# A change to a kernel

A Trainium2 kernel in raw Bass. Each change is traced through the code before it is run; then its result is given, and at the end why.

## The inputs

From the reference program:

~~~python
D_MODEL = 1024
BATCH = 1
SEQ = 256
DEPTH = 2
GMLP_GROUPS = 8
GMLP_GROUP_DIM = 64
GMLP_WIDTH = GMLP_GROUPS * GMLP_GROUP_DIM
CHUNK = 128
MLA_HEADS = 8
QK_NOPE_DIM = 64
QK_ROPE_DIM = 32
V_HEAD_DIM = 64
Q_LORA_RANK = 384
KV_LORA_RANK = 256
QK_HEAD_DIM = QK_NOPE_DIM + QK_ROPE_DIM
MLA_WIDTH = MLA_HEADS * V_HEAD_DIM
ROPE_THETA = 10000.0
Q_BLOCK = 128
IN_SPLITS = (
    GMLP_WIDTH,
    2 * GMLP_WIDTH,
    2 * GMLP_WIDTH + Q_LORA_RANK,
    2 * GMLP_WIDTH + Q_LORA_RANK + KV_LORA_RANK,
    2 * GMLP_WIDTH + Q_LORA_RANK + KV_LORA_RANK + QK_ROPE_DIM,
    2 * GMLP_WIDTH + Q_LORA_RANK + KV_LORA_RANK + QK_ROPE_DIM + D_MODEL,
)
IN_TOTAL = 2 * GMLP_WIDTH + Q_LORA_RANK + KV_LORA_RANK + QK_ROPE_DIM + 2 * D_MODEL
DENSE_FF = 2752
N_EXPERTS = 8
TOP_K = 2
EXPERT_FF = 3584
MOE_BLOCK = 128
N_DENSE = (DEPTH + 1) // 2
N_MOE = DEPTH // 2
EPS = 1e-6
kernel_name = "hybrid_gmlp_mla_moe_block"
_drawn_inputs = setup_inputs
def setup_inputs(seed: int = 0) -> dict:
    key = jax.random.key(seed)
    ks = iter(jax.random.split(key, 32))
    L, D = DEPTH, D_MODEL
    def nrm(shape, scale):
        return jax.random.normal(next(ks), shape, jnp.float32) * scale
    return {
        "x": nrm((BATCH, SEQ, D), 1.0),
        "c": nrm((BATCH, D), 1.0),
        "positions": jnp.broadcast_to(jnp.arange(SEQ, dtype=jnp.int32)[None, :], (BATCH, SEQ)),
        "ada_w": nrm((L, D, 6 * D), D ** -0.5),
        "ada_b": nrm((L, 6 * D), 0.02),
        "norm_mix_pre": 1.0 + nrm((L, D), 0.05),
        "norm_mix_post": 1.0 + nrm((L, D), 0.05),
        "norm_ffn_pre": 1.0 + nrm((L, D), 0.05),
        "norm_ffn_post": 1.0 + nrm((L, D), 0.05),
        "w_in": nrm((L, D, IN_TOTAL), D ** -0.5),
        "gmlp_ln_g": 1.0 + nrm((L, GMLP_WIDTH), 0.05),
        "gmlp_ln_b": nrm((L, GMLP_WIDTH), 0.02),
        "gmlp_ws": nrm((L, GMLP_GROUPS, CHUNK, CHUNK), CHUNK ** -0.5),
        "gmlp_bs": 1.0 + nrm((L, GMLP_GROUPS, CHUNK), 0.02),
        "mla_q_norm": 1.0 + nrm((L, Q_LORA_RANK), 0.05),
        "mla_w_uq": nrm((L, Q_LORA_RANK, MLA_HEADS * QK_HEAD_DIM), Q_LORA_RANK ** -0.5),
        "mla_kv_norm": 1.0 + nrm((L, KV_LORA_RANK), 0.05),
        "mla_w_ukv": nrm((L, KV_LORA_RANK, MLA_HEADS * (QK_NOPE_DIM + V_HEAD_DIM)), KV_LORA_RANK ** -0.5),
        "w_branch_a": nrm((L, GMLP_WIDTH, D), GMLP_WIDTH ** -0.5),
        "w_branch_b": nrm((L, MLA_WIDTH, D), MLA_WIDTH ** -0.5),
        "w_out": nrm((L, D, D), D ** -0.5),
        "ffn_w_gate": nrm((N_DENSE, D, DENSE_FF), D ** -0.5),
        "ffn_w_up": nrm((N_DENSE, D, DENSE_FF), D ** -0.5),
        "ffn_w_down": nrm((N_DENSE, DENSE_FF, D), DENSE_FF ** -0.5),
        "moe_router": nrm((N_MOE, D, N_EXPERTS), D ** -0.5),
        "moe_router_bias": nrm((N_MOE, N_EXPERTS), 0.01),
        "moe_w1": nrm((N_MOE, N_EXPERTS, D, EXPERT_FF), D ** -0.5),
        "moe_w3": nrm((N_MOE, N_EXPERTS, D, EXPERT_FF), D ** -0.5),
        "moe_w2": nrm((N_MOE, N_EXPERTS, EXPERT_FF, D), EXPERT_FF ** -0.5),
    }
def setup_inputs(seed=0):
    import zlib
    import numpy as np
    out = dict(_drawn_inputs(seed))
    spreads = {}
    factors = {'mla_q_norm': 5.888, 'gmlp_ln_b': 2.67}
    for name, (base, spread) in spreads.items():
        noise = np.random.default_rng([zlib.crc32(name.encode()), seed]).standard_normal(out[name].shape)
        drawn = base * np.exp(spread * noise) if base else spread * noise
        out[name] = __import__('jax').numpy.asarray(drawn.astype(out[name].dtype))
    for name, factor in factors.items():
        out[name] = (out[name] * factor).astype(out[name].dtype)
    return out
~~~

## The kernel

This version passes the check below. Parts that the changes do not touch are left out, as marked.

~~~python
import itertools
from contextlib import ExitStack
import numpy as np
import concourse.bass as bass
from concourse import mybir
P = 128
D = 1024
SEQ = 256
T = SEQ // P
K = D // P
L = 2
GROUPS, GDIM = 8, 64
GW = GROUPS * GDIM
HEADS, NOPE, ROPE, VD = 8, 64, 32, 64
QKD = NOPE + ROPE
QR, KVR = 384, 256
# ... lines 17 to 29 left out
EXPERTS = 8
# ... lines 31 to 35 left out
CH = 2048
NRAW, NHIGH = 9, 5
# ... lines 38 to 43 left out
PLACES = ONCE_AT + 4
RETURN = 58
PER_ITEM = 6 * NG
PAIRED = 64
LAST_PAIR = EXPERTS * PER_ITEM - 2
# ... lines 49 to 94 left out
        at = FF_SIZES[:j].count(w)
# ... lines 96 to 113 left out
        for a, (_, _, at) in enumerate(ADA_AT):
# ... lines 115 to 118 left out
STREAM = stream()
RAW_OF = {(kind, n, q): r for r, (kind, n, q) in enumerate(STREAM)}
NR = len(STREAM)
# ... lines 122 to 124 left out
def raw_ring():
    out, free, fills, last = [], [(0, slot) for slot in range(NRAW)], [0] * PLACES, [None] * PLACES
    def fill(slot, r, by):
        out.append((slot, fills[by], last[slot], by))
        last[slot] = r
# ... lines 130 to 141 left out
    at = {slot: n for n, slot in free}
    pairs = [(max(at[a], at[b]), a, b) for a, b in PAIRS]
    for c in range(PAIRED, ITEMS * PER_ITEM, 2):
# ... lines 145 to 150 left out
        fill(a, NR + c, a)
        fill(b, NR + c + 1, b if c == LAST_PAIR else a)
    return out
RING = raw_ring()
LAST_IN = [max(r for r, place in enumerate(RING) if place[0] == slot) for slot in range(PLACES)]
def paired(c):
    return c >= PAIRED and c != LAST_PAIR
GATES = [(l, v) for l, v in ADA if v in (G_M, G_F)]
def spot(kind, g, half=1):
    if kind == "w2":
# ... lines 161 to 164 left out
def item_order():
    out = []
    for g in range(NG):
        out += [(spot(kind, g, 0), kind, g) for kind in ("ua", "ub")]
        if g:
            out.append((spot("w2", g - 1, 0), "w2", g - 1))
# ... lines 171 to 176 stand in the diff
UNITS_ALL = EXPERTS * NG
TINY = EXPERTS - 1
TINY_CAP = P // 4
SMALL_ITEMS = (0, 5, TINY, 6)
LARGE_ITEMS = tuple(range(1, LARGE))
# ... lines 182 to 184 left out
    out, at = [], [0, 0]
# ... lines 186 to 195 left out
SMALL = [i in SMALL_ITEMS for i, _ in UNITS]
# ... lines 197 to 207 left out
ROWS_OUT = {}
for _n in range(UNITS_ALL):
    if _n in FINISH_AT:
        ROWS_OUT[FINISH_AT[_n]] = 16 * (len(ROWS_OUT) + 1)
    if _n == CLEAR_AT:
        ROWS_OUT[END] = 16 * (len(ROWS_OUT) + 1)
ALL_ROWS = max(ROWS_OUT.values())
# ... lines 215 to 218 left out
def unit_chunk(n, kind, half):
    if kind == "w2":
        n += 1
    return max(6 * n - 2, 0) + {"ua": 0, "ub": 2, "w2": 4 if n < UNITS_ALL else 0}[kind] + half
# ... lines 223 to 240 left out
CQ_BANK, KR_BANK, V_BANK, U_BANK = (0, 5), (1, 6), (2, 3), (4, 7)
# ... lines 242 to 251 left out
def build(nc, A, out):
    with ExitStack() as ctx:
        def sb(name, shape, dt=f32):
            return ctx.enter_context(nc.sbuf_tensor(name, shape, dt))
        def sem(name):
            return ctx.enter_context(nc.semaphore(name))
# ... lines 258 to 267 left out
        r4 = sb("r4", [P, 4 * 512])
        r57 = sb("r57", [P, CH])
        r5, r7 = r57[:, 0:D], r57[:, D:CH]
# ... lines 271 to 284 left out
        AB = sb("scale_shift", [P, 2 * L, 2, K])
        ident = sb("ident", [P, P])
        ones = sb("ones", [P, P])
        before = sb("before", [P, P])
# ... lines 289 to 296 left out
        ms, rstd = sb("mean_sq", [P, 4]), sb("rstd", [P, 4])
# ... lines 298 to 320 left out
        ps = ctx.enter_context(nc.psum_tensor("ps", [P, 8, 512], f32))
        y_sb = r2[:, :].rearrange("p (t d) -> p t d", t=T)
# ... lines 323 to 326 left out
        scratch = r3[:, 0:T * D].rearrange("p (t d) -> p t d", t=T)
# ... lines 328 to 335 left out
        S = r4[:, :].rearrange("p (u s) -> p u s", u=4)
# ... lines 337 to 341 left out
        y_exp = r6[:, 0:T * D].rearrange("p (t d) -> p t d", t=T)
        xn = r6[:, T * D:2 * T * D].rearrange("p (t d) -> p t d", t=T)
        o_sb = xn
        x_rows = cbc
        ws = r7[:, :].rearrange("p (g t) -> p g t", g=GROUPS)
        gate_f = r7
# ... lines 348 to 402 left out
        def raw_of(r, e=CH):
            slot = RING[r][0]
            if slot >= ONCE_AT:
                return (r3, r57, behind, row_pair)[slot - ONCE_AT][:, 0:e]
            if slot == HIDDEN_AT:
                return b_whole[1].rearrange("p k s -> p (k s)")[:, 0:e]
            if slot >= TURNED_AT:
                return hT_raw[slot - TURNED_AT][:, 0:e]
            if slot >= HIGH_AT:
                return hi_raw[:, slot - HIGH_AT, 0:e]
            return raw[:, row_of(slot), 0:e] if slot <= NRAW else r6[:, (slot - NRAW - 1) * CH:(slot - NRAW - 1) * CH + e]
# ... lines 414 to 418 left out
        def wait_emptied(engine, r):
            if r >= NR:
                engine.wait_ge(used, NW + r - NR + 1)
# ... lines 422 to 431 left out
        def wait_full(engine, r):
            _, fill, _, by = RING[r]
            engine.wait_ge(raw_full[by], 16 * (fill + (NRAW <= by < ONCE_AT)))
# ... lines 435 to 443 left out
        def col(at, n=1):
# ... lines 445 to 451 left out
        raw_full = [sem(f"raw_full{i}") for i in range(NRAW)] + early_in + half_in + second_in[:1] + [sem(f"once_full{i}") for i in range(4)]
# ... lines 453 to 463 left out
        var_ready, rstd_ready = sem("var_ready"), sem("rstd_ready")
        sq_done, diag_ready, xt_full = (sem(n) for n in ("sq_done", "diag_ready", "xt_full"))
# ... lines 466 to 481 left out
        m_pos, m_gath, m_xf, m_xh, m_x = (sem(n) for n in ("m_pos", "m_gath", "m_xf", "m_xh", "m_x"))
        m_gt, m_gtc, m_silu, m_hb, m_t, m_hh, m_h = (sem(n) for n in ("m_gt", "m_gtc", "m_silu", "m_hb", "m_t", "m_hh", "m_h"))
        m_yc, m_sc, m_acc, m_y0 = sem("m_yc"), sem("m_sc"), sem("m_acc"), sem("m_y0")
        first_hot, idx_full, idx_ready = sem("first_hot"), sem("idx_full"), sem("idx_ready")
        xr_full, xr_act, xr_dve = sem("xr_full"), sem("xr_act"), sem("xr_dve")
# ... lines 487 to 494 stand in the diff
        o_done, out_done = sem("o_done"), sem("out_done")
        v_step, v_loop, v_rows = sem("v_step"), sem("v_loop"), sem("v_rows")
        p_step = sem("p_step")
        block = ctx.enter_context(nc.Block())
        @block.sync
        def _(sp):
            sp.dma_start(c_row, A["c"]).then_inc(c_in, 16)
            for t in range(T):
                sp.dma_start(x[:, t, :], A["x"][0, t * P:(t + 1) * P, :]).then_inc(x_in[t], 16)
            def slot_free(r):
                slot, _, before_, _ = RING[r]
                if before_ is not None:
                    wait_emptied(sp, before_)
                elif slot == NRAW:
                    sp.wait_ge(brT_full, T * L)
                elif slot == ONCE_AT + 3:
                    sp.wait_ge(x_done, T * (L + 1))
                    sp.wait_ge(router_full, 1)
                elif slot == NRAW + 1 or slot >= ONCE_AT:
                    sp.wait_ge(o_full, T * L)
                elif slot == NRAW + 2:
                    sp.wait_ge(mt_full, 4 * L)
                elif slot == HIDDEN_AT:
                    sp.wait_ge(used, CHUNK["m1.ab3"] + 1)
                elif slot >= TURNED_AT:
                    sp.wait_ge(used, CHUNK["m1.wo3"] + 1)
                elif slot >= HIGH_AT:
                    sp.wait_ge(used, max(s for s in range(PLAIN, NW) if (s - PLAIN) % NHIGH == slot - HIGH_AT) + 1)
            def early_load(s):
                _, t, (a, b), _ = WEIGHTS[s]
                sp.dma_start(early[s], A[t][a, b]).then_inc(early_in[s], 16)
            def first_pair(kk, arrived):
                for s in range(2):
                    _, t, (a, b), e = WEIGHTS[s]
                    at = slice(kk * e // 2, (kk + 1) * e // 2)
                    sp.dma_start(early[s][:, at], A[t][a, b][:, at]).then_inc(arrived[s], 16)
            for r, (kind, n, q) in enumerate(STREAM):
                slot_free(r)
                if kind == "first" and q < 2:
                    sp.dma_start(raw_of(r)[:, 0:D], A["w_first"][q, :, 0:D]).then_inc(half_in[q], 16)
                    sp.dma_start(raw_of(r)[:, D:CH], A["w_first"][q, :, D:CH]).then_inc(raw_full[q], 16)
                    if q == 0:
                        sp.dma_start(cols[:, :], A["cols"]).then_inc(consts_in, 16)
                    first_pair(q, (early_in, second_in)[q])
                    continue
                if kind == "first":
                    src, e = A["w_first"][q], CH
                elif kind == "ada":
                    l, v = ADA[n]
                    src, e = A["w_ada"][l, v, q], CH
                else:
                    _, t, (a, b), e = WEIGHTS[n]
                    src = A[t][a, b]
                sp.dma_start(raw_of(r, e), src).then_inc(raw_full[RING[r][0]], 16)
                if kind == "first":
                    early_load(q)
            def moe_load(c, kind, e, g):
                src = A["moe_" + kind]
                src = src[e, g] if isinstance(e, int) else src[bass.ds(e, 1), g, :, :].rearrange("e p n -> p (e n)")
                if paired(c):
                    sp.wait_ge(used, NW + max(RING[NR + c + half][2] for half in range(2)) - NR + 1)
                    sp.dma_start(pair_of(NR + c), src).then_inc(raw_full[RING[NR + c][3]], 16)
                    return
# ... lines 558 to 564 stand in the diff
                    i, g = UNITS[n]
                    moe_load(unit_chunk(n, kind, 0), kind, expert[i], g)
            def item_loads(i, e):
                for c, kind, g in item_order() + LAST:
                    moe_load(i * PER_ITEM + c, kind, e, g)
            for n, (i, g) in enumerate(UNITS):
                if g == 0 and i:
                    sp.wait_ge(experts_ready, 1)
                    expert[i] = sp.value_load(info[0:1, i:i + 1], min_val=0, max_val=EXPERTS - 1)
                unit_loads(n, ("ua", "ub"))
                if n:
# ... lines 576 to 582 stand in the diff
            sp.wait_ge(route_ready, 1)
            spare = sp.value_load(info[0:1, ITEMS:ITEMS + 1], min_val=0, max_val=SPARE)
            store(0)
            with sp.If(spare > 0):
                for i in range(EXPERTS, ITEMS):
                    with sp.If(spare > i - EXPERTS):
                        item_loads(i, sp.value_load(info[0:1, i:i + 1], min_val=0, max_val=EXPERTS - 1))
                store(1)
                sp.wait_ge(out_done, 128)
            sp.wait_ge(out_done, 64)
        @block.gpsimd
        def _(pool):
# ... lines 595 to 602 left out
            def take_gate(g, dst, s):
                pool.wait_ge(gate_out, 16 * (g + 1))
                pool.dma_start(dst[:, :], gate_rows[g:g + 1].rearrange("o p k -> o (p k)").to_broadcast([P, D])).then_inc(s, 16)
# ... lines 606 to 610 left out
            pool.memset(ident[:, :], 0.0).then_inc(p_step, 1)
# ... lines 612 to 637 left out
            def link(ins):
                steps[0] += 1
                ins.then_inc(p_step, 1)
                pool.wait_ge(p_step, steps[0])
# ... lines 642 to 692 left out
            pool.tensor_copy(slots_s[:, 0:HALF_CAP], slots[:, 0:HALF_CAP]).then_inc(small_ready, 1)
            pool.tensor_copy(slots_s[:, HALF_CAP:P], slots[:, 0:HALF_CAP]).then_inc(small_ready, 1)
# ... lines 695 to 716 left out
            def scatter_rows(i):
                f = FINISHED[i]
                pool.wait_ge(m_yc, f)
                small = i in SMALL_ITEMS
                if ROWS_OUT[i] > 16:
                    pool.wait_ge(rows_out, ROWS_OUT[i] - 16)
                parts = P // small_cap(i) if small else 1
                pool.indirect_dma_start(out={1: rows_y, 2: half_rows_y, 4: quarter_rows_y}[parts],
                                        out_offset=bass.IndirectOffsetOnAxis(ap=yidx[:, i:i + 1], axis=0),
                                        in_=y_rows[small][:, 0:D // parts], in_offset=None,
                                        bounds_check=K_TOP * SEQ * parts - 1, oob_is_err=False).then_inc(rows_out, 16)
            def clear_rows(i):
# ... lines 729 to 731 left out
                pool.wait_ge(rows_out, ROWS_OUT[i] - 16)
                pool.indirect_dma_start(out=half_rows_y, out_offset=bass.IndirectOffsetOnAxis(ap=yidx[:, i:i + 1], axis=0),
                                        in_=no_rows, in_offset=None,
                                        bounds_check=2 * K_TOP * SEQ - 1, oob_is_err=False).then_inc(rows_out, 16)
            for n in range(UNITS_ALL):
                if n in FINISH_AT:
                    scatter_rows(FINISH_AT[n])
                if n == CLEAR_AT:
# ... lines 740 to 751 stand in the diff
                for c, dst in enumerate((y_exp[:, t, :], y_second[t][:, :])):
# ... lines 753 to 759 stand in the diff
            def hi_part(s):
                r = RAW_OF["w", s, 0]
                e = WEIGHTS[s][3]
                wait_full(act, r)
                if s >= PLAIN + NHIGH:
                    act.wait_ge(used, s - NHIGH + 1)
                act.activation(high_of(s, e), raw_of(r, e), ACT.Copy).then_inc(hi_done, 1)
# ... lines 767 to 772 left out
            def moe_hi(*chunks):
                for c in chunks:
                    if c in SPLIT_NO:
                        r, s = NR + c, split_at(c)
                        wait_full(act, r)
                        act.wait_ge(used, split_used(s - NHIGH))
                        act.activation(high_of(s), raw_of(r), ACT.Copy).then_inc(hi_done, 1)
            def item_hi(i, lo_c, hi_c):
                moe_hi(*range(i * PER_ITEM + lo_c, i * PER_ITEM + hi_c))
            roots, sums = [0], [0]
            def std(acc, at):
                roots[0] += 1
                act.wait_ge(var_ready, roots[0])
                act.wait_ge(sq_done, sums[0])
                act.activation(rstd[:, at:at + 1], acc[:, 1:2], ACT.Sqrt, bias=acc[:, 0:1]).then_inc(rstd_ready, 1)
            def root(n, at=0):
                roots[0] += 1
                act.wait_ge(var_ready, roots[0])
                act.activation(rstd[:, at:at + n], ms[:, at:at + n], ACT.Sqrt).then_inc(rstd_ready, 1)
            def x_norm():
                for t in range(T):
                    act.wait_ge(x_squared, t + 1)
                    act.activation(rstd[:, T + t:T + t + 1], msx[:, t, 1:2], ACT.Sqrt, bias=msx[:, t, 0:1]).then_inc(x_rooted, 1)
            def square_half(dst, src, half, acc):
                act.activation(dst, src, ACT.Square, scale=D ** -0.5, accum_out=acc[:, half:half + 1]).then_inc(sq_done, 1)
# ... lines 798 to 817 left out
            def h_high(m, t, b):
                k0 = 2 * b
                if b == 2:
                    act.wait_ge(xt_full, 4 * m + 2 * t + 2)
                    for k in (k0, k0 + 1):
                        a = act.activation(hf[:, k, t * P:(t + 1) * P], ps[:, X_BANK[t] + 1, (k - 4) * P:(k - 3) * P], ACT.Identity,
                                           scale=AB[:, m, 0, k:k + 1], bias=AB[:, m, 1, k:k + 1])
# ... lines 825 to 842 left out
            def h_first(k):
# ... lines 844 to 846 left out
                act.activation(h0[:, k, :], ps[:, X_FIRST[b], (k % 2) * SEQ:(k % 2 + 1) * SEQ], ACT.Identity,
                               scale=AB[:, 0, 0, k:k + 1], bias=AB[:, 0, 1, k:k + 1]).then_inc(hf_ready, 1)
# ... lines 849 to 857 left out
            def mixer(l):
# ... lines 859 to 885 left out
                for kk in range(LATC):
                    act.wait_ge(latT_full, 3 * l + kk // 2 + 1)
                    at = COL_QN + l * QC + kk if kk < QC else COL_KVN + l * KC + kk - QC
                    act.activation(bTh[:, kk, :], ps[:, [5, 6, 0][kk // 2], (kk % 2) * SEQ:(kk % 2 + 1) * SEQ],
                                   ACT.Identity, scale=col(at)).then_inc(latTh_ready, 1)
# ... lines 891 to 917 left out
                def exps(u):
                    heads, keys = (4, P) if u < 2 else (2, SEQ)
                    act.wait_ge(nmx_ready, 6 * l + UNIT_AT[u] + 1)
                    for h in range(heads):
                        m = act.activation(S[:, u % 4, h * keys:(h + 1) * keys], S[:, u % 4, h * keys:(h + 1) * keys],
                                           ACT.Exp, bias=nmx[:, u, h:h + 1], scale=QKD ** -0.5,
                                           accum_out=psum_p[:, u, h:h + 1])
# ... lines 925 to 1021 left out
            act.activation(r4[:, 1024:1024 + T * EXPERTS], r4[:, 1024:1024 + T * EXPERTS], ACT.Exp).then_inc(ex_done, 1)
            def first_scaled(h):
                act.wait_ge(m_gath, h + 1)
                for kk in (2, 3):
                    k = 4 * h + kk
                    m = act.activation(x_small(0)[:, k, :], ps[:, GATHER_BANK[k // 2], (k % 2) * P:(k % 2) * P + HALF_CAP], ACT.Identity,
                                       scale=AB[:, 3, 0, k:k + 1], bias=AB[:, 3, 1, k:k + 1])
                m.then_inc(x0_act, 1)
            def rows_scaled(i, h):
# ... lines 1031 to 1039 left out
                for kk in range(4):
                    k = 4 * h + kk
                    cap = small_cap(i) if small else P
                    m = act.activation(x_small(i)[:, k, 0:cap] if small else x_staged[:, k, :],
                                       ps[:, 3, kk * P:kk * P + cap], ACT.Identity,
                                       scale=AB[:, 3, 0, k:k + 1], bias=AB[:, 3, 1, k:k + 1])
                m.then_inc(m_xf, 1)
            def rows_hi(i, h):
# ... lines 1048 to 1051 left out
                else:
                    act.wait_ge(used, NW + max(LAST_IN[TURNED_AT:HIDDEN_AT]) - NR + 1)
# ... lines 1054 to 1065 left out
            def weighted_y(i):
                small, before_ = i in SMALL_ITEMS, same_kind_before(FINISH, i)
                act.wait_ge(used, NW + unit_chunk(FINAL[i], "w2", 1) + 1)
                if before_ is not None:
                    act.wait_ge(rows_out, ROWS_OUT[before_])
                if small:
                    w = D * small_cap(i) // P
                    act.activation(y_rows[True][:, 0:w], ps[:, 6, 0:w], ACT.Identity, scale=held[:, i, 2:3]).then_inc(m_yc, 1)
                else:
                    act.activation(y_rows[False].rearrange("p (c s) -> p c s", c=2), ps[:, 4:6, :], ACT.Identity,
                                   scale=held[:, i, 2:3]).then_inc(m_yc, 1)
            def up_done(n, kind):
                act.wait_ge(used, NW + unit_chunk(n, kind, 1) + 1)
            def unit(n):
# ... lines 1080 to 1093 left out
                if (i, g) == (END, 3):
                    act.wait_ge(m_gt, 1)
                    act.activation(r4[:, 512:512 + SEQ], ps[:, 3, 0:SEQ], ACT.Copy).then_inc(m_gtc, 1)
# ... lines 1097 to 1117 left out
            def spare_item(i):
# ... lines 1119 to 1125 left out
                for g in range(NG):
# ... lines 1127 to 1132 left out
                    if g == 3:
                        act.wait_ge(m_gt, i - (EXPERTS - 2))
                        act.activation(r4[:, 512:512 + SEQ], ps[:, 7, 0:SEQ], ACT.Copy).then_inc(m_gtc, 1)
# ... lines 1136 to 1139 left out
            def last_y():
                act.wait_ge(rows_out, ROWS_OUT[LARGE_ITEMS[-1]])
                act.wait_ge(used, NW + EXPERTS * PER_ITEM)
                act.activation(r5[:, 0:512], ps[:, 6, :], ACT.Copy).then_inc(m_yc, 1)
            def drain(i):
                act.wait_ge(m_y0, i - (EXPERTS - 1))
                act.activation(r5[:, 0:512], ps[:, 4, :], ACT.Copy).then_inc(m_yc, 1)
                act.wait_ge(used, i * PER_ITEM + (NW + PER_ITEM))
                act.activation(r5[:, 512:1024], ps[:, 5, :], ACT.Copy).then_inc(m_yc, 1)
            def y_half(q):
                act.activation(scratch[:, q // 2, (q % 2) * 512:(q % 2 + 1) * 512], y_exp[:, q // 2, (q % 2) * 512:(q % 2 + 1) * 512],
                               ACT.Square, scale=D ** -0.5, accum_out=ms[:, q:q + 1]).then_inc(sq_done, 1)
            for h in range(2):
                first_scaled(h)
            for n in range(UNITS_ALL):
                unit(n)
# ... lines 1156 to 1163 stand in the diff
            spare = act.value_load(info[0:1, ITEMS:ITEMS + 1], min_val=0, max_val=SPARE)
            with act.If(spare > 0):
                for i in range(EXPERTS, ITEMS):
                    with act.If(spare > i - EXPERTS):
                        spare_item(i)
                        drain(i)
                act.wait_ge(sum_ready, 1)
                for q in range(4):
                    y_half(q)
# ... lines 1173 to 1175 left out
        def _(dve):
            steps = [0]
            def link(ins):
                steps[0] += 1
                ins.then_inc(v_step, 1)
                dve.wait_ge(v_step, steps[0])
# ... lines 1182 to 1237 left out
            def lo_part(s):
                r, e = RAW_OF["w", s, 0], WEIGHTS[s][3]
                dve.wait_ge(hi_done, s - PLAIN + 1)
                dve.tensor_tensor(low_of(r, e), raw_of(r, e), high_of(s, e).bitcast(f32), ALU.subtract).then_inc(raw_done, 1)
# ... lines 1242 to 1249 left out
            roots = [0]
            def root(n):
                link(dve.tensor_scalar(ms[:, 0:n], ms[:, 0:n], EPS, None, ALU.add))
                dve.reciprocal(ms[:, 0:n], ms[:, 0:n]).then_inc(var_ready, 1)
                roots[0] += 1
                dve.wait_ge(rstd_ready, roots[0])
            def mean_square(src, scratch, at, width):
                return dve.scalar_tensor_tensor(scratch, src, 1.0 / width, src, ALU.mult, ALU.mult, accum_out=ms[:, at:at + 1])
            def moe_lo(*chunks):
                for c in chunks:
                    if c in SPLIT_NO:
                        r, s = NR + c, split_at(c)
                        dve.wait_ge(hi_done, s - PLAIN + 1)
                        dve.tensor_tensor(low_of(r), raw_of(r), high_of(s).bitcast(f32), ALU.subtract).then_inc(raw_done, 1)
            def item_lo(i, lo_c, hi_c):
                moe_lo(*range(i * PER_ITEM + lo_c, i * PER_ITEM + hi_c))
            squares = [0]
            def diagonal(t):
                dve.tensor_scalar(diag[:, t, :], ident[:, :], rstd[:, T + t:T + t + 1], None, ALU.mult).then_inc(diag_ready, 1)
# ... lines 1269 to 1283 left out
            def guard(acc):
                squares[0] += 2
                dve.wait_ge(sq_done, squares[0] - 1)
# ... lines 1287 to 1290 left out
            def mixed(n, t, last, gate):
                if t:
                    dve.wait_ge(used, CHUNK[last] + 1)
# ... lines 1294 to 1302 left out
            def residual_half(n, t, half):
                at = slice(half * 512, (half + 1) * 512)
                dve.scalar_tensor_tensor(x[:, t, at], (y_late if n == L else y_sb)[:, t, at], rstd[:, t:t + 1], x[:, t, at], ALU.mult,
                                         ALU.add).then_inc(x_done if half else xh_done, 1)
            def residual(n, t):
                dve.wait_ge(rstd_ready, roots[0])
# ... lines 1309 to 1311 left out
            def turned(t):
                guard(msx[:, t, :])
                dve.wait_ge(rstd_ready, roots[0])
# ... lines 1315 to 1317 left out
                else:
                    for half in range(2):
                        at = slice(half * 512, (half + 1) * 512)
                        dve.tensor_scalar(y_sb[:, t, at], x[:, t, at], rstd[:, T + t:T + t + 1], None, ALU.mult).then_inc(xs_ready, 1)
# ... lines 1322 to 1351 left out
            for t in range(T):
                dve.wait_ge(x_in[t], 16)
                dve.scalar_tensor_tensor(y_sb[:, t, :], x[:, t, :], 1.0 / D, x[:, t, :], ALU.mult, ALU.mult,
                                         accum_out=msx[:, t, 1:2]).then_inc(x_squared, 1)
# ... lines 1356 to 1703 left out
            def hidden(n):
                dve.wait_ge(m_silu, n + 1)
                dve.wait_ge(used, NW + unit_chunk(n, "ub", 1) + 1)
# ... lines 1707 to 1713 left out
            def small_hidden(n):
                dve.wait_ge(m_silu, n + 1)
                dve.wait_ge(used, NW + unit_chunk(n, "ub", 1) + 1)
                w = up_width(n)
                dve.tensor_tensor(h_small[:, 0:w], h_small[:, 0:w], ps[:, UP_BANKS[n][0], w:2 * w], ALU.mult).then_inc(m_sm, 1)
# ... lines 1719 to 1727 left out
            def add_y(i, q, bank=7):
                ya = y_exp[:, q // 2, (q % 2) * 512:(q % 2 + 1) * 512]
                if q == 0 and i >= EXPERTS:
                    dve.wait_ge(m_acc, (i - (EXPERTS - 1)) * 4)
                dve.wait_ge(m_sc, (i - (EXPERTS - 1)) * 4 + q + 1)
                dve.tensor_tensor(ya, ya, ps[:, bank, :], ALU.add).then_inc(m_acc, 1)
            def written_rows():
# ... lines 1735 to 1737 left out
                for t in range(T):
                    for c in range(K_TOP):
                        at = slice(K_TOP * t + c, K_TOP * t + c + 1)
                        link(dve.scalar_tensor_tensor(ex[:, t, :], rank[:, t, :], float(c), lg[:, t, :], ALU.is_equal, ALU.mult,
                                                      accum_out=there[:, at]))
# ... lines 1743 to 1811 left out
            def drain(i):
                for q in range(4):
                    add_y(i, q, DRAIN[q])
                dve.wait_ge(m_acc, (i - (EXPERTS - 1)) * 4 + 4)
                dve.memset(small[:, 0:1], 0.0)
            def y_inverse(t):
                squares[0] += 2
                dve.wait_ge(sq_done, squares[0])
                link(dve.scalar_tensor_tensor(ms[:, 2 * t:2 * t + 1], ms[:, 2 * t:2 * t + 1], EPS, ms[:, 2 * t + 1:2 * t + 2],
                                              ALU.add, ALU.add))
                dve.reciprocal(ms[:, t:t + 1], ms[:, 2 * t:2 * t + 1]).then_inc(var_ready, 1)
                roots[0] += 1
            def gated(t):
                return dve.tensor_tensor(y_sb[:, t, :], y_exp[:, t, :], gate_f[:, :], ALU.mult)
            def last_residual(t):
                for half in range(2):
                    at = slice(half * 512, (half + 1) * 512)
                    dve.scalar_tensor_tensor(o_sb[:, t, at], y_sb[:, t, at], rstd[:, t:t + 1], x[:, t, at],
                                             ALU.mult, ALU.add).then_inc(o_done, 1)
# ... lines 1831 to 1855 stand in the diff
                        drain(i)
                dve.memset(small[:, 1:2], 0.0).then_inc(sum_ready, 1)
                gated(0)
                link(gated(1))
# ... lines 1860 to 1867 stand in the diff
                pe.matmul(o, wh, mh, start=first, stop=False)
                pe.matmul(o, wh, ml, start=False, stop=False)
                return pe.matmul(o, wl, mh, start=False, stop=last)
            def chunk(name):
                s = CHUNK[name]
# ... lines 1873 to 1909 left out
            def block_products(k):
                pe.wait_ge(hf_ready, k + 1)
                parts = (("ck", QR + KVR + ROPE, ((CQ_BANK, 0, QR), (KR_BANK, QR, KVR + ROPE))), ("v", GW, ((V_BANK, 0, GW),)))
# ... lines 1913 to 2291 left out
            def slot_rows(i):
# ... lines 2293 to 2300 left out
                for t in range(T):
                    m = pe.matmul(ps[:, 4 if p < 3 else 3, 0:4], r4[:, 512 + t * P:512 + (t + 1) * P], vals[:, t, :], start=(t == 0), stop=(t == T - 1))
                m.then_inc(idx_full, 1)
            def turn_rows(i, h):
# ... lines 2305 to 2308 left out
                for kk in range(4):
                    k = 4 * h + kk
                    for t in range(T):
                        m = pe.matmul(ps[:, 3, kk * P:kk * P + width], x[:, t, k * P:(k + 1) * P], r4[:, t * P:t * P + width],
                                      start=(t == 0), stop=(t == T - 1))
                m.then_inc(m_gath, 1)
            def moe_part(c):
                pe.wait_ge(raw_done, NR + SPLIT_NO[c] + 1)
                return high_of(split_at(c)), low_of(NR + c)
# ... lines 2318 to 2323 stand in the diff
                width = total * cap // P
                for q in range(P // cap):
                    m = pe.matmul(ps[q * cap:(q + 1) * cap, bank, 0:width], stationary,
                                  w[:, at + q * width:at + (q + 1) * width], start=first, stop=last)
                return m
            def banks_free(n):
                before_ = max((j for j in range(n) if set(UP_BANKS[j]) & set(UP_BANKS[n])), default=None)
                if before_ is not None:
                    if SMALL[before_]:
                        pe.wait_ge(m_sm, N_SMALL[before_ + 1])
                    else:
                        pe.wait_ge(m_hb, N_LARGE[before_ + 1])
            def small_up(n, kind):
                i, g = UNITS[n]
                cap, width, bank = small_cap(i), up_width(n), UP_BANKS[n][0]
                for half in range(2):
# ... lines 2340 to 2343 left out
                    w = whole_part(unit_chunk(n, kind, half))
# ... lines 2345 to 2354 left out
            def unit_up(n, kind):
# ... lines 2356 to 2361 left out
                for half in range(2):
                    wh, wl = moe_part(unit_chunk(n, kind, half))
                    for kk, j in itertools.product(range(2), range(2)):
                        k = 4 * (kind == "ub") + 2 * half + kk
                        w = slice((2 * kk + j) * GRP, (2 * kk + j + 1) * GRP)
                        m = three(ps[:, j, :], xh[:, k, :], xl[:, k, :], wh[:, w], wl[:, w], k == 0, k == K - 1)
                    m.then_inc(used, 1)
            def unit_turn(n):
                if SMALL[n]:
                    pe.wait_ge(m_sm, N_SMALL[n + 1])
                else:
                    pe.wait_ge(m_hb, N_LARGE[n + 1])
                src = h_small if SMALL[n] else h_large
                for c in range(up_width(n) // P if SMALL[n] else 4):
                    m = pe.transpose(ps[:, 2, c * P:(c + 1) * P], src[:, c * P:(c + 1) * P], ident[:, :])
                m.then_inc(m_t, 1)
            def unit_down(n, turn_next=False):
                i, g = UNITS[n]
                small = SMALL[n]
                if g == 0:
                    before_ = same_kind_before(FINISH + [END], i)
                    if before_ is not None:
                        pe.wait_ge(m_yc, FINISHED[before_])
                    elif not small:
                        pe.wait_ge(idx_ready, 3)
# ... lines 2387 to 2394 stand in the diff
                                       g == 0 and c == 0, g == NG - 1 and c == 3)
                        m.then_inc(used, 1)
                        if turn_next and half == 0:
                            unit_turn(n + 1)
                    return
                for half in range(2):
                    wh, wl = moe_part(unit_chunk(n, "w2", half))
                    for cc, q in itertools.product(range(2), range(2)):
                        c = 2 * half + cc
                        w = slice(cc * D + q * 512, cc * D + (q + 1) * 512)
# ... lines 2405 to 2431 left out
            def spare_item(i):
# ... lines 2433 to 2444 left out
                pe.wait_ge(m_acc, (i - (EXPERTS - 1)) * 4)
# ... lines 2446 to 2463 left out
            def spare_down(i, g, turn_next=False, last=False):
                pe.wait_ge(m_h, i * NG + g + 1)
                for half in range(2):
# ... lines 2467 to 2470 left out
                    for cc, q in order:
                        c = 2 * half + cc
                        k = 4 * (g % 2) + c
                        w = slice(cc * D + q * 512, cc * D + (q + 1) * 512)
                        m = three(ps[:, 4 + q, :], bTh[:, k, 0:P], bTl[:, k, 0:P], wh[:, w], wl[:, w],
                                  g == 0 and c == 0, g == NG - 1 and c == 3)
                        if last and half and (cc, q) == (1, 0):
# ... lines 2478 to 2481 left out
            def scatter(i, q, bank=7):
                if q and bank == 7:
                    pe.wait_ge(m_acc, (i - (EXPERTS - 1)) * 4 + q)
                m = pe.matmul(ps[:, bank, :], r4[:, 512 + (q // 2) * P:512 + (q // 2 + 1) * P], r5[:, (q % 2) * 512:(q % 2 + 1) * 512],
                              start=True, stop=True)
                m.then_inc(m_sc, 1)
            def drain(i):
                spare_down(i, NG - 1, last=True)
                pe.wait_ge(m_gtc, i - (EXPERTS - 2))
                for q in range(4):
# ... lines 2492 to 2504 stand in the diff
            last_scatter()
            pe.wait_ge(route_ready, 1)
            spare = pe.value_load(info[0:1, ITEMS:ITEMS + 1], min_val=0, max_val=SPARE)
            with pe.If(spare > 0):
                for i in range(EXPERTS, ITEMS):
# ... lines 2510 to 2512 left out
OUT_SHAPE = (1, SEQ, D)
# ... lines 2514 to 2543 left out
    both = np.stack([i["moe_w1"][0], i["moe_w3"][0]], 1).reshape(EXPERTS, 2, 2, 4, P, NG, GRP)
# ... lines 2545 to 2580 left out
~~~

## The check

Each version is built for the chip and then run in the instruction-level simulator with its race detector on. The run must end, and the outputs must be finite and agree with the reference within bounds. A version can fail by a data race, a semaphore race, a deadlock, NaN or inf, wrong values, a read of memory that it has not written, or a refusal by the build. The simulator fills memory that was never written with NaN and refuses most reads of bytes that still belong to an earlier tile. The race detector takes semaphore waits and drains, with what follows from them, as order. Queue order serves between TensorE's matmuls and transposes, except in the row-tile case below; on another engine it does not order a compute instruction's write after an earlier compute instruction's read, whatever the distance. It also counts as data races, when nothing orders them, two engines on one PSUM bank and 32-partition quadrant, reads included; two matmuls from different row tiles of one tiling mode into one bank and quadrant; and two Pool instructions in which different Q7 cores both read or both write the same 16 partitions, the cores being counted from each operand's start partition. A wait on an engine's compute instruction covers its earlier compute instructions. Most reads of SBUF or PSUM bytes last written under another tensor's name are refused, padding included.

## Change 1, to the kernel above

~~~diff
--- before.py
+++ after.py
@@ -171,6 +171,7 @@
     return out
 LAST = [(PER_ITEM - 2, "w2", NG - 1)]
 DRAIN = (7, 0, 1, 2)
+SUM_BANK = (4, 5, 1, 3)
 LARGE = 5
 HALF_CAP = P // 2
 K_TOP = 2
@@ -487,8 +488,9 @@
         bw_ready, bw_full, ov_ready, hot0_ready, x0_act = (sem(n) for n in ("bw_ready", "bw_full", "ov_ready", "hot0_ready", "x0_act"))
         x0_dve = sem("x0_dve")
         ym_done, xh_done, hf_dve, hbt_full, rs_ready = (sem(n) for n in ("ym_done", "xh_done", "hf_dve", "hbt_full", "rs_ready"))
-        rows_out, y_in, y_whole = sem("rows_out"), sem("y_in"), sem("y_whole")
-        m_sm = sem("m_sm")
+        rows_out, y_whole = sem("rows_out"), sem("y_whole")
+        y_in = [sem(f"y_in{t}") for t in range(T)]
+        m_sm, last_half_in = sem("m_sm"), sem("last_half_in")
         rows_marked, y_cleared = sem("rows_marked"), sem("y_cleared")
         tiny_slots = sem("tiny_slots")
         small_ready, experts_ready, half_ready = sem("small_ready"), sem("experts_ready"), sem("half_ready")
@@ -558,7 +560,11 @@
                 for half in range(2):
                     r = NR + c + half
                     slot_free(r)
-                    sp.dma_start(raw_of(r), src[:, half * CH:(half + 1) * CH]).then_inc(raw_full[RING[r][3]], 16)
+                    parts = 2 if c + half == LAST_PAIR + 1 else 1
+                    for q in range(parts):
+                        at, w = q * CH // parts, CH // parts
+                        landed = last_half_in if parts == 2 and q == 0 else raw_full[RING[r][3]]
+                        sp.dma_start(raw_of(r)[:, at:at + w], src[:, half * CH + at:half * CH + at + w]).then_inc(landed, 16)
             expert = {0: 0}
             def unit_loads(n, kinds):
                 for kind in kinds:
@@ -576,7 +582,7 @@
                     unit_loads(n - 1, ("w2",))
             unit_loads(UNITS_ALL - 1, ("w2",))
             def store(n):
-                for i, (t, half) in enumerate(((1, 0), (1, 1), (0, 0), (0, 1))):
+                for i, (t, half) in enumerate(((0, 0), (0, 1), (1, 0), (1, 1))):
                     sp.wait_ge(o_done, 4 * n + i + 1)
                     at = slice(half * 512, (half + 1) * 512)
                     sp.dma_start(out[0, t * P:(t + 1) * P, at], o_sb[:, t, at]).then_inc(out_done, 16)
@@ -740,12 +746,14 @@
                     clear_rows(END)
                     wait_emptied(pool, LAST_IN[ONCE_AT + 1])
                     take_gate(3, gate_f, gate_f_in)
-            pool.wait_ge(rows_out, ALL_ROWS)
             pool.wait_ge(m_gath, 2 * EXPERTS)
             wait_emptied(pool, LAST_IN[NRAW + 1])
             for t in range(T):
+                if t:
+                    pool.wait_ge(rows_out, ROWS_OUT[TINY])
                 pool.memset(y_second[t][:, :], 0.0).then_inc(y_cleared, 1)
             pool.memset(y_exp, 0.0).then_inc(y_cleared, 1)
+            pool.wait_ge(rows_out, ALL_ROWS)
             pool.wait_ge(rows_marked, 1)
             pool.wait_ge(y_cleared, T + 2)
             for t in range(T):
@@ -753,7 +761,7 @@
                     at = K_TOP * t + c
                     pool.indirect_dma_start(out=dst, out_offset=None, in_=rows_y[0:K_TOP * SEQ],
                                             in_offset=bass.IndirectOffsetOnAxis(ap=final_row[:, at:at + 1], axis=0),
-                                            bounds_check=K_TOP * SEQ - 1, oob_is_err=False).then_inc(y_in, 16)
+                                            bounds_check=K_TOP * SEQ - 1, oob_is_err=False).then_inc(y_in[t], 16)
         @block.scalar
         def _(act):
             done = [PLAIN]
@@ -1156,8 +1164,9 @@
             act.activation(warm[:, :], warm[:, :], ACT.Sqrt)
             last_y()
             for q in range(4):
-                act.wait_ge(m_acc, q + 1)
-                y_half(q)
+                act.wait_ge(m_sc, q + 1)
+                act.activation(scratch[:, q // 2, (q % 2) * 512:(q % 2 + 1) * 512], ps[:, SUM_BANK[q], :],
+                               ACT.Square, scale=D ** -0.5, accum_out=ms[:, q:q + 1]).then_inc(sq_done, 1)
                 if q % 2:
                     root(1, q // 2)
             act.wait_ge(route_ready, 1)
@@ -1831,25 +1840,29 @@
             first_x()
             for n in range(UNITS_ALL):
                 unit(n)
-            dve.wait_ge(y_in, 16 * T * K_TOP)
             for t in range(T):
+                dve.wait_ge(y_in[t], 16 * K_TOP)
                 dve.tensor_tensor(y_exp[:, t, :], y_exp[:, t, :], y_second[t][:, :], ALU.add).then_inc(y_whole, 1)
-            dve.wait_ge(y_whole, T)
             dve.wait_ge(gate_f_in, 16 * L)
-            for q in range(3):
-                add_y(EXPERTS - 1, q, DRAIN[q])
+            def gated_sum(q):
+                at = slice(q % 2 * 512, (q % 2 + 1) * 512)
+                dve.wait_ge(m_sc, q + 1)
+                return dve.tensor_tensor(y_sb[:, q // 2, at], ps[:, SUM_BANK[q], :], gate_f[:, at], ALU.mult)
+            gated_sum(1)
+            link(gated_sum(0))
             y_inverse(0)
-            add_y(EXPERTS - 1, 3, DRAIN[3])
-            dve.wait_ge(m_acc, 4)
-            gated(1)
+            gated_sum(2)
+            dve.wait_ge(rstd_ready, roots[0])
+            last_residual(0)
+            link(gated_sum(3))
             y_inverse(1)
-            link(gated(0))
             dve.wait_ge(rstd_ready, roots[0])
             last_residual(1)
-            last_residual(0)
             spare = dve.value_load(info[0:1, ITEMS:ITEMS + 1], min_val=0, max_val=SPARE)
             with dve.If(spare > 0):
                 dve.wait_ge(out_done, 64)
+                for q in range(4):
+                    dve.tensor_copy(y_exp[:, q // 2, (q % 2) * 512:(q % 2 + 1) * 512], ps[:, SUM_BANK[q], :]).then_inc(m_acc, 1)
                 for i in range(EXPERTS, ITEMS):
                     with dve.If(spare > i - EXPERTS):
                         spare_item(i)
@@ -1860,8 +1873,8 @@
                 y_inverse(0)
                 y_inverse(1)
                 dve.wait_ge(rstd_ready, roots[0])
+                last_residual(0)
                 last_residual(1)
-                last_residual(0)
         @block.tensor
         def _(pe):
             def three(o, wh, wl, mh, ml, first, last):
@@ -2318,6 +2331,9 @@
             def whole_part(c):
                 wait_full(pe, NR + c)
                 return raw_of(NR + c)
+            def half_part(c):
+                pe.wait_ge(last_half_in, 16)
+                return raw_of(NR + c)
             def part(i, c):
                 return moe_part(i * PER_ITEM + c)
             def beside(bank, total, cap, stationary, w, at, first, last):
@@ -2387,8 +2403,13 @@
                 pe.wait_ge(m_h, n + 1)
                 if small:
                     for half in range(2):
-                        w = whole_part(unit_chunk(n, "w2", half))
+                        last = unit_chunk(n, "w2", half) == LAST_PAIR + 1
+                        if last:
+                            others(0)
+                        w = half_part(LAST_PAIR + 1) if last else whole_part(unit_chunk(n, "w2", half))
                         for cc in range(2):
+                            if last and cc:
+                                w = whole_part(LAST_PAIR + 1)
                             cap, turned = small_cap(i), up_width(n) // P
                             c = 2 * half + cc
                             m = beside(6, D, cap, hT_small(n)[:, c % turned, c // turned * cap:(c // turned + 1) * cap], w, cc * D,
@@ -2492,13 +2513,25 @@
                     if q < 2:
                         pe.wait_ge(m_yc, EXPERTS + 2 * (i - EXPERTS) + q + 1)
                     scatter(i, q, DRAIN[q])
+            def others(q):
+                if q == 0:
+                    pe.wait_ge(m_yc, EXPERTS - 1)
+                    pe.wait_ge(m_gtc, 1)
+                if q % 2 == 0:
+                    pe.wait_ge(y_whole, q // 2 + 1)
+                pe.matmul(ps[:, SUM_BANK[q], :], ident[:, :], y_exp[:, q // 2, q % 2 * 512:(q % 2 + 1) * 512], start=True, stop=False)
+            def last_rows(q):
+                at = slice(q % 2 * HALF_CAP, (q % 2 + 1) * HALF_CAP)
+                pe.matmul(ps[:, SUM_BANK[q], :], r4[at, 512 + q // 2 * P:512 + (q // 2 + 1) * P], r5[at, 0:512],
+                          start=False, stop=True).then_inc(m_sc, 1)
             def last_scatter():
-                pe.wait_ge(m_gtc, 1)
+                others(1)
                 pe.wait_ge(m_yc, EXPERTS)
-                for q in range(4):
-                    at = slice(q % 2 * HALF_CAP, (q % 2 + 1) * HALF_CAP)
-                    pe.matmul(ps[:, DRAIN[q], :], r4[at, 512 + q // 2 * P:512 + (q // 2 + 1) * P], r5[at, 0:512],
-                              start=True, stop=True).then_inc(m_sc, 1)
+                last_rows(0)
+                last_rows(1)
+                for q in range(2, 4):
+                    others(q)
+                    last_rows(q)
             for n in range(UNITS_ALL):
                 unit(n)
             unit_down(UNITS_ALL - 1)
~~~

### Trace

1. The hunks in order.
- New constant `SUM_BANK = (4, 5, 1, 3)`.
- `y_in` becomes one semaphore per t. `last_half_in` is new.
- SP: chunk `LAST_PAIR + 1` is loaded as two DMAs of 1024 columns, the first on `last_half_in`, the second on `raw_full`.
- SP: `store` order becomes t = 0 then t = 1.
- Pool: `wait_ge(rows_out, ALL_ROWS)` moves below the memsets. The t = 1 memset waits for `ROWS_OUT[TINY]`.
- Pool: the gathers increment `y_in[t]`.
- ACT: the squares read `ps[:, SUM_BANK[q], :]` after `m_sc`, where they read `y_exp` after `m_acc`.
- DVE: a wait per t on `y_in`; `gated_sum(q)` reads `ps[:, SUM_BANK[q], :]` in the order 1, 0, 2, 3; `add_y` leaves the main path; PSUM-to-`y_exp` copies increment `m_acc` in the spare branch.
- DVE spare branch: residual order 0, 1.
- PE: `half_part` waits on `last_half_in`.
- PE: `unit_down` calls `others(0)` and uses the half chunk.
- PE: `others(q)` (identity matmul, `start=True`) and `last_rows(q)` (`start=False`, increments `m_sc`).

2. Split load. With CH = 2048, q = 0 writes columns 0:1024 and q = 1 writes 1024:2048. On PE, cc = 0 reads `w` from `cc * D` = 0 over D = 1024 columns after `wait_ge(last_half_in, 16)`. cc = 1 calls `whole_part`, whose `wait_full` sees one increment of 16 on `raw_full`, the same count as before. `paired(LAST_PAIR)` is false, so this loop does run for that chunk. `last_half_in` gets a single DMA. Both halves are covered.

3. `m_sc` values on PE. Order: `others(0)`, `others(1)`, `last_rows(0)` gives 1, `last_rows(1)` gives 2, `others(2)`, `last_rows(2)` gives 3, `others(3)`, `last_rows(3)` gives 4. Each bank holds one group: `start=True` on 128 partitions, then an accumulate. `last_rows(0)` uses rows 0:64 into bank 4 and `last_rows(1)` rows 64:128 into bank 5, so two row tiles of one mode never share a bank. Operands are SBUF, output is PSUM, 512 fp32 columns per matmul.

4. Who reads each bank after `m_sc`? ACT: `act.wait_ge(m_sc, q + 1)` then `activation(..., ps[:, SUM_BANK[q], :], ACT.Square, ...)`. DVE: `dve.wait_ge(m_sc, q + 1)` then `tensor_tensor(y_sb..., ps[:, SUM_BANK[q], :], gate_f...)`. Both read all 128 partitions of the same bank. The Trainium skill, "PSUM — Partial Sum Buffer", states that a ScalarE read together with a VectorE read on one bank and quadrant collides, and the check counts it as a data race. In the old code only DVE read the drain banks. An order is therefore needed between ACT and DVE for each of the four banks.

5. Bank 5 (q = 1). DVE's first PSUM read is `gated_sum(1)`. The waits in front of it are `y_in[t]`, `gate_f_in` and `m_sc >= 2`. None is incremented by the ACT squares. What they imply from ACT through PE stops at `pe.wait_ge(m_yc, EXPERTS)`, the `last_y` copy, which precedes the squares. On ACT, the q = 1 square waits only on `m_sc >= 2`, and the q = 0 iteration has no `root`, so no DVE semaphore is waited on in between. The removed `act.wait_ge(m_acc, q + 1)` was the DVE-to-ACT edge here. Both engines are released by the same value 2 and nothing orders their reads of bank 5.

6. Bank 4 (q = 0). ACT reads at `m_sc >= 1`. DVE's `link(gated_sum(0))` waits on `m_sc >= 1` and afterwards on its own `v_step`. The first wait on ACT is `dve.wait_ge(sq_done, squares[0])` inside `y_inverse(0)`, which comes after both reads. Swapping the order to 1, 0 staggers the reads in time at best and adds no semaphore edge. Bank 4 is unordered as well.

7. Bank 1 (q = 2). DVE's `gated_sum(2)` follows `y_inverse(0)`, whose wait covers squares 0 and 1 only. ACT's square 2 follows `root(1, 0)`, which waits on `var_ready` from the reciprocal in `y_inverse(0)`. That covers DVE's reads of banks 5 and 4, but `gated_sum(2)` comes after that reciprocal. The two reads of bank 1 race.

8. Bank 3 (q = 3). `gated_sum(3)` follows `wait_ge(rstd_ready, roots[0])`, which covers ACT up to `root(1, 0)`. Square 3 comes later on ACT and waits only on `m_sc >= 4`. Again there is no edge.

9. Does anything stop the run before these reads? `others(0)` waits on `m_yc >= 7`, `m_gtc >= 1` and `y_whole >= 1`. `y_whole` needs `y_in[0] >= 32`, which needs the Pool gathers. Those need `rows_out >= ALL_ROWS`, `m_gath >= 16` and `wait_emptied(pool, LAST_IN[NRAW + 1])`. `ROWS_OUT` counts the `FINISH_AT` items and the clear of `END`; `last_y` is a separate path whose `m_yc` increment is the eighth. `LAST_IN[NRAW + 1]` and `FINISH_AT` rest on lines left out, so whether that chunk is consumed before `LAST_PAIR + 1` cannot be computed. The printed lines show no cycle.

10. PE overwrites of banks 4 and 3. `others(0)` writes bank 4 after `m_yc >= EXPERTS - 1`, which covers the `weighted_y` reads of `ps[:, 4:6]`. `m_gtc >= 1` covers ACT's copy out of bank 3. Earlier readers of bank 1 depend on `UP_BANKS`, which is left out.

11. Moved Pool waits. The gathers still follow `wait_ge(rows_out, ALL_ROWS)` and `y_cleared`. The t = 0 memset and the `y_exp` memset lose part of their cover; the buffers behind `y_second` and `y_rows` are left out, so an earlier race there cannot be shown. `y_in[t]` receives two DMAs each and is waited at the full 32.

12. `y_exp` into PE: `wait_ge(y_whole, q // 2 + 1)` covers q = 0 and q = 2, and q = 1 and q = 3 follow behind those waits on the same queue. Stores: `last_residual(0)` increments `o_done` to 1 and 2, `last_residual(1)` to 3 and 4, matching the new `store` order in both branches. In the spare branch the four copies restore `m_acc` to 4.

13. Weighing. The build sees legal operands: one PSUM input per DVE instruction and fp32 throughout. The one fault that the printed lines establish is the pair of ACT and DVE reads on banks 5, 4, 1 and 3, with only a shared wait on `m_sc`. It lies on the main path and is missing an edge on every schedule. A deadlock around `others(0)` rests on unseen lines and ranks below it. The forecast is a data race reported as a PSUM bank conflict, first on bank 4 or 5.

Verdict before the run: it fails with a data race (chance of passing: 7 in 100).

### Result

The version failed with a data race.

~~~text
PsumBankConflict: PSUM bank conflict (core 0): Activation READ(ps) and the earlier DVE READ(ps) both use PSUM bank 4, partitions 0-31, and nothing orders them: the earlier instruction is DVE instruction #983 and engine Activation is only synchronized with DVE instructions through #980.
Prior Instruction I-5870 : DVE TensorTensor wait:S[m_sc]>=1 out=[dt.float32@raw_set+18432:[[20480, 128], [1, 512]]] in=[dt.float32@ps_set+2048:[[4096, 128], [1, 512]], dt.float32@r57_set+1024:[[2048, 128], [1, 512]]] op=AluOpType.mult  update:S[v_step]++1
Current Instruction I-3211 : ACT Activation wait:S[m_sc]>=1 out=[dt.float32@r3_set:[[2048, 128], [1, 512]], dt.float32@mean_sq_set:[[4, 128], [1, 1]]] in=[dt.float32@ps_set+2048:[[4096, 128], [1, 512]], 0, 0.03125, 0] func=ActivationFunctionType.Square  update:S[sq_done]++1
~~~

## Trying a fix

Steps 5 to 8 found this; step 6 covers the reported pair. DVE #983 is `gated_sum(0)`, the Activation read is square 0, both released by `m_sc` 1 on bank 4. All four `gated_sum` reads need to follow their squares, which `sq_done` already counts.

~~~diff
--- before.py
+++ after.py
@@ -1845,7 +1845,9 @@
                 dve.tensor_tensor(y_exp[:, t, :], y_exp[:, t, :], y_second[t][:, :], ALU.add).then_inc(y_whole, 1)
             dve.wait_ge(gate_f_in, 16 * L)
+            squared = squares[0]
             def gated_sum(q):
                 at = slice(q % 2 * 512, (q % 2 + 1) * 512)
                 dve.wait_ge(m_sc, q + 1)
+                dve.wait_ge(sq_done, squared + q + 1)
                 return dve.tensor_tensor(y_sb[:, q // 2, at], ps[:, SUM_BANK[q], :], gate_f[:, at], ALU.mult)
             gated_sum(1)
~~~

The base is fixed before `y_inverse(0)` adds 2, so products 1, 0, 2, 3 wait for squares 1, 0, 2, 3. Square 2 needs only `root(1, 0)`, whose `var_ready` comes from `y_inverse(0)`, ahead of `gated_sum(2)`; no cycle arises. The count rests on `squares[0]` matching the earlier `sq_done` increments, as `y_inverse` already assumes. A hidden fault in the spare branch or in the accumulate across matmul tile sizes remains the main risk. Chance of passing: 85 in 100.

The patched version passed the check.

The run confirms that the four edges satisfy the race detector and that values and end hold; the patched version was not run on a chip. The patch cures the fault. `gated_sum(1)` now waits for squares 0 and 1, though square 0 reads another bank: ACT issues square 0 first, so a wait for square 1 covers it. "All four `gated_sum` reads need to follow" is too strong: the opposite order also serves. "Square 2 needs only `root(1, 0)`" omits `m_sc >= 3`. That `squares[0]` matches rests on left-out lines.

## Why change 1 failed

The rule stands in the check and in the Trainium skill, "PSUM — Partial Sum Buffer": two engines may not touch one PSUM bank and quadrant unordered, read against read included. In the kernel before the change only DVE read the drain banks here, and ACT read `y_exp` behind `act.wait_ge(m_acc, q + 1)`. By the skill page, such reads overlapping on a chip raise `PSUM_COLLISION` and mostly return wrong data (not run).

The trace in hindsight. Step 4 set the rule and step 6 found the reported pair on bank 4. Steps 5, 7 and 8 named banks 5, 1 and 3; the message names none of them, but the patched version adds an edge for each. Which of those edges the check would have demanded was not tested one by one.

Step 4's "An order is therefore needed" holds, and the `m_sc` values 1 to 4 of step 3 recount correctly.

Steps 9, 10 and 11 rested on left-out lines (`FINISH_AT`, `LAST_IN`, `UP_BANKS`, `y_second`). The first run already got past `y_in` and `others(0)`, so no deadlock arose there. The patched version keeps those lines and the moved Pool waits and passes, which settles those doubts for the simulator only. Whether the check's inputs enter the spare branch is not shown.

To carry over. When a change gives a PSUM bank and quadrant a second reading engine, list both readers and find a wait, or a chain of waits, that leads from one read to the other, in either direction. A shared wait on the matmul's semaphore, or a swapped issue order, does not order them.
